# A change to a kernel

A Trainium2 kernel in raw Bass. Each change is traced through the code before it is run; then its result is given, and at the end why.

## The inputs

From the reference program:

~~~python
D_MODEL = 1024
BATCH = 1
SEQ = 1024
DEPTH = 2
DEC_BATCH = 8
DEC_SEQ = 1
PAST_LEN = 1024
PAGE_SIZE = 128
N_EVEN = (DEPTH + 1) // 2
N_ODD = DEPTH // 2
DH_A = 64
H_A = (D_MODEL // 2) // DH_A
H_IDX = 8
D_IDX = 64
TOPK_MAX = 256
QBLK = 128
NUM_BUCKETS = 32
MAX_DISTANCE = 128
H_R = 4
DV_R = (D_MODEL // 2) // H_R
DK_R = DV_R // 2
RET_CHUNK = 128
ROPE_BASE = 10000.0
D_INNER = 2 * D_MODEL
P_SSM = 64
NH_SSM = D_INNER // P_SSM
G_SSM = 8
HPG = NH_SSM // G_SSM
N_STATE = 128
CONV_W = 4
CONV_DIM = D_INNER + 2 * G_SSM * N_STATE
SSD_CHUNK = 128
D_FF = 4 * D_MODEL
EPS = 1e-6
EVEN_SIZES = (H_A * DH_A, H_A * DH_A, H_A * DH_A, H_IDX * D_IDX, D_IDX, H_IDX,
              H_R * DK_R, H_R * DK_R, H_R * DV_R, H_R * DV_R)
EVEN_IN = sum(EVEN_SIZES)
EVEN_OUT = H_A * DH_A + H_R * DV_R
ODD_SIZES = (D_INNER, CONV_DIM, NH_SSM)
ODD_IN = sum(ODD_SIZES)
kernel_name = 'dsa_retention_ssd_hybrid_step'
~~~

The reference program's inputs, by name, type and shape:

~~~text
x_prompt: float32 [1, 1024, 1024]
x_sample: float32 [8, 1, 1024]
cache_k: float32 [1, 80, 128, 8, 64]
cache_v: float32 [1, 80, 128, 8, 64]
cache_idx_k: float32 [1, 80, 128, 64]
state_ret: float32 [1, 8, 4, 64, 128]
state_conv: float32 [1, 8, 3, 4096]
state_ssm: float32 [1, 8, 32, 64, 128]
page_table: int32 [8, 8]
rel_bias: float32 [32, 8]
norm_mix: float32 [2, 1024]
norm_mlp: float32 [2, 1024]
norm_final: float32 [1024]
w_in_even: float32 [1, 1024, 3656]
w_out_even: float32 [1, 1024, 1024]
w_in_odd: float32 [1, 1024, 6176]
conv_w: float32 [1, 4, 4096]
conv_b: float32 [1, 4096]
dt_bias: float32 [1, 32]
a_log: float32 [1, 32]
d_skip: float32 [1, 32]
ssm_norm: float32 [1, 2048]
w_out_odd: float32 [1, 2048, 1024]
w_up: float32 [2, 1024, 4096]
w_down: float32 [2, 4096, 1024]
~~~

## The kernel

This version passes the check below. Parts that the changes do not touch are left out, as marked.

~~~python
from contextlib import ExitStack, contextmanager
import numpy as np
import concourse.bass as bass
from concourse import mybir
F32 = mybir.dt.float32
F32R = mybir.dt.float32r
I32 = mybir.dt.int32
BF16 = mybir.dt.bfloat16
U8 = mybir.dt.uint8
ALU = mybir.AluOpType
ACT = mybir.ActivationFunctionType
AX_X = mybir.AxisListType.X
P = 128
D_MODEL = 1024
KT = D_MODEL // P
SEQ = 1024
NBLK = SEQ // P
NS = 8
TOK = SEQ + NS
# ... lines 20 to 23 left out
DH = 64
# ... lines 25 to 29 left out
DKR = 64
DVR = 128
D_INNER = 2048
PS = 64
NH = 32
G = 8
HPG = NH // G
NST = 128
CW = 4
# ... lines 39 to 45 left out
    def __init__(self, sem, count=0):
        self.sem, self.count, self.reg = sem, count, None
    def value(self):
        return self.count if self.reg is None else self.reg + self.count
    def up(self, ins, by=1):
# ... lines 51 to 117 left out
        self.psum = ctx.enter_context(nc.psum_tensor("psum", [P, 8, 512], F32))
        self.ident = self.take("ident_sb", [P, P])
        self.upto = self.take("upto_sb", [P, P])
        self.ones = self.take("ones_sb", [P, P])
        self.gains = self.take("gains_sb", [P, 5, KT])
        self.eps = self.take("eps_sb", [P, 1])
# ... lines 124 to 142 left out
    def sem(self, name):
        self.names += 1
        sem = self.nc.alloc_semaphore(name=f"{name}_{self.names}")
        self.stage_sems.append(sem)
        return sem
# ... lines 148 to 151 left out
    def hold(self, eng):
        eng.sem_inc(self.s_held[eng.engine], 1)
    def tally(self, name):
        return Tally(self.sem(name))
    def take(self, name, shape, dt=F32):
        n = 2 if dt == BF16 else 4
        for s in shape[1:]:
            n *= s
        self.names += 1
        t = self.nc.alloc_sbuf_tensor_at(f"{name}_{self.names}", shape, dt, offset=self.top)
        self.top += (n + 31) // 32 * 32
        assert self.top <= self.end, (name, self.top, self.end)
        return t
    def bank(self, n, rows=P, cols=512):
        return self.psum[0:rows, n, 0:cols]
    def load_weights(self, sp, u, par, src, width=P, held=False):
# ... lines 168 to 211 left out
    def tile(self, par, t, rows=P):
# ... lines 213 to 228 left out
    B.x_base = B.top
    B.x = B.take("x_sb", [P, KT, TOK])
# ... lines 231 to 320 left out
    B.top = x_end
# ... lines 322 to 324 left out
    def __init__(self, B, gain, width=P, keep=None):
        self.B, self.gain, self.width, self.keep = B, gain, width, keep
# ... lines 327 to 329 left out
        self.rstd = B.take("rstd_sb", [P, TOK])
        B.top = mark
        self.s_rstd, self.s_tmp, self.s_high, self.s_low = (B.sem(n) for n in ("rstd", "normed", "normed_high", "normed_low"))
# ... lines 333 to 344 left out
        B, nc = self.B, self.B.nc
# ... lines 346 to 357 left out
        B, nc = self.B, self.B.nc
# ... lines 359 to 372 left out
        B, nc = self.B, self.B.nc
# ... lines 374 to 388 left out
        B, nc = self.B, self.B.nc
# ... lines 390 to 392 left out
        self.B, self.gain = B, gain
        self.high, self.low = pair if pair else (None, None)
        mark = B.top
        B.top = B.fold_base
        self.sq = B.take("square_sb", [P, TOK])
        self.acc = B.take("square_total_sb", [P, TOK])
        self.rstd = B.take("rstd_sb", [P, TOK])
        B.top = mark
# ... lines 401 to 404 left out
        B, nc = self.B, self.B.nc
# ... lines 406 to 419 left out
        B = self.B
        dve.wait_ge(self.s_high, k + 1)
        B.nc.vector.scalar_tensor_tensor(out=self.low[:, k, :], in0=B.x[:, k, :], scalar=B.gains[:, self.gain, k:k + 1],
                                         in1=self.high[:, k, :].bitcast(F32), op0=ALU.mult,
                                         op1=ALU.subtract).then_inc(self.s_low, 1)
    def first_unit(self, pe, u, width=P):
        B, nc = self.B, self.B.nc
# ... lines 427 to 443 left out
        B, nc = self.B, self.B.nc
# ... lines 445 to 452 left out
        B, nc = self.B, self.B.nc
# ... lines 454 to 463 left out
    def __init__(self, B, layer, norm, pair, U0, after=None):
        self.B, self.norm, self.U0, self.after = B, norm, U0, after
# ... lines 466 to 477 left out
        B = self.B
# ... lines 479 to 489 left out
        B, last = self.B, self.GROUPS - 1
# ... lines 491 to 499 left out
        B, norm, last = self.B, self.norm, self.GROUPS - 1
# ... lines 501 to 535 left out
        B, nc, last = self.B, self.B.nc, self.GROUPS - 1
# ... lines 537 to 583 left out
        B, nc, last = self.B, self.B.nc, self.GROUPS - 1
# ... lines 585 to 619 left out
        self.B, self.fold = B, fold
        mark = B.top
        B.top = B.act_base
        self.rows = B.take("y_rows_sb", [P, NBLK + 1, D_MODEL])
        self.gain = B.take("final_gain_rows_sb", [P, D_MODEL])
        self.rstd = B.take("row_rstd_sb", [P, NBLK + 1])
        B.top = mark
# ... lines 627 to 629 left out
        B, nc = self.B, self.B.nc
# ... lines 631 to 639 left out
    def finish(self, pe):
        B, nc, fold = self.B, self.B.nc, self.fold
        pe.wait_ge(fold.s_sq, KT)
        pe.wait_ge(fold.s_acc, KT - 2)
        for blk in range(NBLK + 1):
            rows = P if blk < NBLK else NS
            c = slice(blk * P, blk * P + rows)
            nc.tensor.matmul(B.psum[0:rows, 2, blk:blk + 1], fold.acc[:, c], B.ones[:, 0:1], start=True, stop=False)
            ins = nc.tensor.matmul(B.psum[0:rows, 2, blk:blk + 1], fold.sq[:, c], B.ones[:, 0:1], start=False, stop=True)
        ins.then_inc(self.s_sum, 1)
        for k in range(KT):
            ins = nc.tensor.transpose(B.psum[0:NS, k // 4, (k % 4) * P:(k % 4 + 1) * P], B.x[:, k, SEQ:TOK], B.ident[:])
        ins.then_inc(self.s_turned, 1)
# ... lines 653 to 658 left out
        B, nc = self.B, self.B.nc
        act.wait_ge(self.s_sum, 1)
        for rows, c in ((P, slice(0, NBLK)), (NS, slice(NBLK, NBLK + 1))):
# ... lines 662 to 664 left out
        for rows, c in ((P, slice(0, NBLK)), (NS, slice(NBLK, NBLK + 1))):
# ... lines 666 to 681 left out
        B = self.B
# ... lines 683 to 695 left out
KEYS_S = PAGES * P + 1
TWO = 32 + HIDX
# ... lines 698 to 710 left out
        self.B = B
# ... lines 712 to 715 left out
        B.bias_rows = B.nc.dram_tensor("bias_rows_scratch", (P, HA, 384), F32, kind="Internal").ap()
# ... lines 717 to 722 left out
        B, nc = self.B, self.B.nc
# ... lines 724 to 729 left out
        B, nc = self.B, self.B.nc
# ... lines 731 to 740 left out
        act.dma_start(self.B.bias_rows, bass.AP(tensor=self.scratch.tensor, offset=0,
                                                ap=[[0, P], [384, HA], [1, 384]])).then_inc(self.s_line, 16)
# ... lines 743 to 746 left out
    B.retention_base = B.top
    B.scores_s = B.take("sample_scores_sb", [NS, KEYS_S + 7])
    B.pages = B.take("page_table_sb", [1, NS * PAGES], I32)
    B.flags = B.nc.alloc_sbuf_tensor_at("flags_sb", [P, 3 * 512 * 4], U8, offset=B.top)
    B.qkv_s = B.take("sample_qkv_rows_sb", [NS, 3, 512])
    B.bias_s = B.take("sample_bias_sb", [P, 2, HA])
    B.even_top = B.top
    B.future = B.take("future_sb", [P, P])
    B.scores = B.take("scores_sb", [P, SCORE_COLS])
# ... lines 756 to 767 left out
    rs = B.take("sample_relu_sb", [TWO, 2, KEYS_S + 7])
# ... lines 769 to 777 left out
    s_small = B.tally("sample_index_ready")
# ... lines 779 to 992 left out
    B.top = mark
class Threshold:
    BITS = 31
    def __init__(self, B, chains, place):
        self.B, self.chains = B, chains
# ... lines 998 to 1005 left out
        for S in chains:
# ... lines 1007 to 1018 left out
    def counts(self, dve, compare):
        for c, S in enumerate(self.chains):
            self.s.up(dve.tensor_scalar(self.flag[c], S, self.at(c), 0.0, compare, ALU.add,
                                        accum_out=self.count[0:S.shape[0], c:c + 1]))
# ... lines 1023 to 1037 left out
        S = self.chains[c]
        rows, n = S.shape
# ... lines 1040 to 1049 left out
class Samples:
# ... lines 1051 to 1060 left out
        self.B = B
# ... lines 1062 to 1075 left out
        B.top = (B.end - 6400) // 64 * 64
        self.bias = B.take("sample_mask_bias_sb", [P, NS, PAGES, HA])
# ... lines 1078 to 1089 left out
        B.top = mark
    def take_ring(self):
        B = self.B
# ... lines 1093 to 1146 left out
        B, nc = self.B, self.B.nc
# ... lines 1148 to 1170 left out
    def probs_dve(self, dve, n):
        B, nc = self.B, self.B.nc
        def step(ins):
            done(dve, ins, self.s_step)
# ... lines 1175 to 1247 left out
        B, nc = self.B, self.B.nc
# ... lines 1249 to 1262 left out
        B, nc = self.B, self.B.nc
# ... lines 1264 to 1269 left out
        B, nc = self.B, self.B.nc
# ... lines 1271 to 1299 left out
    B.qkv = B.take("qkv_sb", [P, 12, TOK])
# ... lines 1301 to 1306 left out
    B.r_scratch = nc.dram_tensor("retention_scratch", (12, P, TOK), F32, kind="Internal").ap()
# ... lines 1308 to 1310 left out
    B.s_spill = s_spill = [B.sem("unit_spilled_even"), B.sem("unit_spilled_odd")]
# ... lines 1312 to 1369 left out
    B.top = mark
def keys_and_values(B, smp):
    nc = B.nc
    B.vn = B.take("v_rows_sb", [P, NBLK, 512])
    B.bias = B.take("bias_sb", [P, HA, 2 * P])
# ... lines 1375 to 1378 left out
    B.s_k, B.s_v = B.sem("k_stored"), B.sem("v_stored")
    steps = [(part, NBLK) for part in range(3)] + [(part, b) for part in (1, 2) for b in range(NBLK)]
# ... lines 1381 to 1444 left out
    B.top = mark
class Rotary:
    FROM = 5 * HA // 2
    def __init__(self, B):
        self.B = B
# ... lines 1450 to 1456 left out
        B = self.B
# ... lines 1458 to 1467 left out
    def dve(self, dve, q):
# ... lines 1469 to 1472 left out
        scale = DKR ** -0.5 if a >= 2 else 1.0
# ... lines 1474 to 1484 left out
def attend(B, smp):
    nc = B.nc
    mark = B.top
    B.rotary = rotary = Rotary(B)
# ... lines 1489 to 1499 left out
    spread = B.take("inverse_spread_sb", [P, 512])
# ... lines 1501 to 1506 left out
        B.sem(x) for x in ("mask_scaled", "near_mask", "logit_products", "far_logits", "logits", "probs", "probs_turned",
                           "probs_copied", "values_weighted", "sum_inverse", "att", "att_high", "att_low"))
# ... lines 1509 to 1533 left out
    with nc.Block() as block:
# ... lines 1535 to 1638 left out
        def _(dve):
            def logits(n):
# ... lines 1641 to 1650 left out
                if far:
                    nc.vector.tensor_tensor_reduce(out=logit[:, n % 3, 0:far], in0=ps[:, 0:far], in1=mask(i)[:, 0:far],
                                                   scale=-DH ** -0.5, scalar=start, op0=ALU.add, op1=ALU.min,
                                                   accum_out=mx[:, n % 3, 0:1]).then_inc(s_far, 1)
                    dve.wait_ge(s_far, n + 1 - 2 * HA)
                    start = mx[:, n % 3, 0:1]
                nc.vector.tensor_tensor_reduce(out=logit[:, n % 3, far:L], in0=ps[:, far:L], in1=near[:, n % NEAR, 0:w],
                                               scale=-DH ** -0.5, scalar=start, op0=ALU.add, op1=ALU.min,
                                               accum_out=mx[:, n % 3, 1:2]).then_inc(s_log, 1)
# ... lines 1660 to 1685 left out
        def _(act):
            def prob(n):
# ... lines 1688 to 1692 left out
                nc.scalar.activation(logit[:, n % 3, 0:L], logit[:, n % 3, 0:L], ACT.Exp, bias=mx[:, n % 3, 1:2], scale=-1.0,
                                     accum_out=total[:, i % 2, h:h + 1]).then_inc(s_prob, 1)
# ... lines 1695 to 1727 left out
    B.top = mark
def retention(B, w_next):
# ... lines 1730 to 1744 left out
    state = B.take("retention_state_sb", [P, 2, 2, P])
# ... lines 1746 to 1990 left out
    B.top = mark
class ProjectAdd:
    def __init__(self, B, w, U0, after):
        self.B, self.w, self.U0, self.after = B, w, U0, after
# ... lines 1995 to 1997 left out
        B, U0 = self.B, self.U0
# ... lines 1999 to 2002 left out
        B, U0 = self.B, self.U0
# ... lines 2004 to 2008 left out
        B, U0 = self.B, self.U0
# ... lines 2010 to 2014 left out
        B, U0 = self.B, self.U0
# ... lines 2016 to 2073 left out
class Steps:
    POOL_K = (0, 2, 4, 6)
    def __init__(self, B, fold, u):
# ... lines 2077 to 2083 stand in the diff
        (self.s_raw, self.s_bias, self.s_soft, self.s_soft_done, self.s_turned, self.s_rows, self.s_values, self.s_ready,
         self.s_sums, self.s_sumc, self.s_exp, self.s_dend, self.s_h, self.s_hc, self.s_ch, self.s_chc) = (B.sem(x) for x in (
# ... lines 2086 to 2088 left out
        self.s_small, self.s_keep = B.sem("small_loaded"), B.sem("x_kept")
# ... lines 2090 to 2093 left out
        B.acs_scratch = B.nc.dram_tensor("decay_sum_scratch", (NH, SEQ), F32, kind="Internal").ap()
# ... lines 2095 to 2118 left out
    def load_small(self, sp):
        B, nc = self.B, self.B.nc
        with nc.allow_non_contiguous_dma("small per-head and per-channel values, once"):
            for n, name in enumerate(("dt_bias", "a_log", "d_skip")):
                sp.dma_start(self.sm[:, n:n + 1], B.i[name].rearrange("o h -> h o")).then_inc(self.s_small, 16)
            for j in range(CW):
# ... lines 2125 to 2131 stand in the diff
            if k == KT - 2:
                B.load_weights(sp, u, self.par, self.w_in[:, :, COL_DT:COL_DT + NH], NH)
            if k == KT - 1:
# ... lines 2135 to 2141 stand in the diff
        self.B.split_high(act, self.u + 1, 1 - self.par)
    def low_first(self, pool):
        self.B.split_low(pool, self.u, self.par, NH)
# ... lines 2145 to 2151 left out
    def store_sums(self, sp):
        sp.wait_ge(self.s_sumc, 2)
        sp.dma_start(self.B.acs_scratch, self.acst[:]).then_inc(self.s_acst, 16)
    def await_stored(self, sp):
        sp.wait_ge(self.s_acst, 16)
# ... lines 2157 to 2163 stand in the diff
        pool.wait_ge(self.s_high, k + 1)
        B.nc.gpsimd.tensor_tensor(B.hl[:, k, :], B.x[:, k, :], B.hh[:, k, :].bitcast(F32),
# ... lines 2166 to 2212 left out
    def act_softplus(self, act):
# ... lines 2214 to 2220 left out
        nc.scalar.activation(self.dtt[:], self.dtt[:], ACT.Exp, scale=-1.0).then_inc(self.s_soft, 1)
        nc.scalar.activation(sm[:, 3:4], sm[:, 1:2], ACT.Exp).then_inc(self.s_soft, 1)
        act.wait_ge(self.s_soft, 3)
        nc.scalar.activation(self.dtt[:], self.dtt[:], ACT.Ln, bias=B.ones[0:NH, 0:1]).then_inc(self.s_soft_done, 1)
# ... lines 2225 to 2231 stand in the diff
        nc.scalar.activation(B.chs[:, :, NS:2 * NS], B.chs[:, :, NS:2 * NS], ACT.Exp).then_inc(self.s_exp, 1)
    def dve_normed(self, dve):
# ... lines 2234 to 2279 left out
    def dve_sums(self, dve):
# ... lines 2281 to 2284 left out
        nc.vector.tensor_copy(B.acs[:], B.psum[:, 5, 0:HC]).then_inc(self.s_sumc, 1)
        nc.vector.tensor_copy(self.tot[:], B.psum[:, 5, HC:2 * HC]).then_inc(self.s_sumc, 1)
        dve.wait_ge(self.s_sumc, 4)
        nc.vector.tensor_tensor(B.dend[:], self.tot[:], B.acs[:], ALU.subtract).then_inc(self.s_sumc, 1)
        dve.wait_ge(self.s_ch, 1)
# ... lines 2290 to 2296 stand in the diff
def mamba_groups(B, nxt, steps):
    nc = B.nc
    mark = B.top
    PAD = CW - 1
    steps.take_lasting()
    pre = B.take("conv_in_sb", [P, 4, PAD + TOK])
    post = B.take("conv_out_sb", [P, 4, TOK])
    z = B.take("z_sb", [P, 2, TOK])
    steps.hrow_base = B.top
    bc = B.take("decay_sum_spread_sb", [P, HPG, SEQ])
    acc = B.take("conv_sum_sb", [P, 2, TOK])
# ... lines 2308 to 2310 left out
    xdt = B.take("x_dt_sb", [P, 2, 256])
    xdec = B.take("x_decayed_sb", [P, 2, 256])
# ... lines 2313 to 2319 stand in the diff
    B.hist = B.take("conv_history_sb", [P, 32, NS * (CW - 1)])
# ... lines 2321 to 2327 stand in the diff
    B.top = steps.hrow_base
    steps.hrow = B.take("history_rows_sb", [NS * (CW - 1), CONV_DIM])
    B.top = B.fold_base
# ... lines 2331 to 2338 stand in the diff
    par = lambda e: (U0 + e) % 2
    w_in = B.i["w_in_odd"][0].rearrange("(k p) n -> p k n", p=P)
    w_pair = lambda c0: w_in[:, :, c0:c0 + G * 256].rearrange("p k (g e m) -> e g p k m", e=2, m=P)
    w_one = lambda c0: w_in[:, :, c0:c0 + G * P].rearrange("p k (g m) -> g p k m", m=P)
# ... lines 2343 to 2353 stand in the diff
    SLOT = {0: [0], 1: [1], 2: [2], 3: [3], 4: [4], 5: [5], 7: [6], 8: [7], 9: [8]}
    def unit(g, e):
# ... lines 2356 to 2361 stand in the diff
        opening()
        if tallies:
            with counted(eng, G - 1, *tallies) as g:
# ... lines 2365 to 2377 left out
    with nc.Block() as block:
        @block.sync
        def _(sp):
# ... lines 2381 to 2391 left out
            def part(g, nx, more):
                if g is not None:
                    sp.wait_ge(S["chunk_y"], g * NBLK)
# ... lines 2395 to 2400 stand in the diff
                    for b in range(NS):
                        sp.dma_start(st[:, b], B.i["state_ssm"][0, b].rearrange("(g c two) q n -> g (two q) c n", g=G, two=2)
                                     [bass.ds(g, 1)].rearrange("o p c n -> p (o c) n")).then_inc(s_st, 16)
# ... lines 2404 to 2408 left out
                if nx is None:
# ... lines 2410 to 2412 left out
                    sp.wait_ge(S["conv_sum"], G * 4)
                    sp.wait_ge(S["conv_rows_turned"], G)
                    nxt.load_x(sp, 0)
                    for e in range(2, 6):
                        nxt.load_unit(sp, e)
                    sp.wait_ge(S["chunk_turned"], G * 8)
                    sp.wait_ge(S["sample_gated"], G)
                    sp.wait_ge(S["diagonal"], G * 2)
                    nxt.load_x(sp, 1)
                    nxt.load_x(sp, 2)
                    nxt.load_unit(sp, 6)
            def ahead(sp):
                for e in range(AHEAD):
                    nxt.load_unit(sp, e)
            rounds_ahead(sp, opening, part, ahead)
        @block.gpsimd
        def _(pool):
# ... lines 2430 to 2440 left out
            def store_conv_rows(g):
                pool.wait_ge(S["conv_rows_kept"], g + 1)
                B.hold(pool)
                for j0, n, c0, w in ((0, 2, g * 256, 256), (2, 1, g * P + D_INNER, P), (3, 1, g * P + (D_INNER + G * NST), P)):
                    src = cst[:, j0:j0 + n, :].rearrange("p j c -> p (j c)")
                    pool.dma_start(B.o["conv_prompt"][0, 0][:, bass.ds(c0, w)], src[0:PAD]).then_inc(s_cout, 16)
                    pool.dma_start(B.o["conv_sample"][0, :, CW - 2, :][:, bass.ds(c0, w)], src[PAD:PAD + NS]).then_inc(s_cout, 16)
            def finish(g):
                pool.wait_ge(S["state_rows"], g + 1)
# ... lines 2450 to 2457 stand in the diff
            def opening():
# ... lines 2459 to 2462 left out
                for e in range(2, 6):
# ... lines 2464 to 2470 stand in the diff
                    pool.wait_ge(S["conv_out"], g * 4 + 4)
                    pool.wait_ge(S["sample_gated"], g)
                    diagonals(2)
                for k in range(9):
# ... lines 2475 to 2481 left out
                    if k < NBLK:
                        n = k
                        await_group(pool, S["rows_copied"], g, NBLK, n + 1)
                        B.hold(pool)
                        nc.gpsimd.tensor_tensor(xdec[:, n % 2, :].rearrange("p (h q) -> p h q", h=HPG),
# ... lines 2487 to 2499 stand in the diff
                            B.hold(pool)
                            nc.gpsimd.tensor_tensor(ste[:].rearrange("p (h q) -> p h q", h=HPG),
                                                    state[:, (n - 1) % 2, :].rearrange("p (h q) -> p h q", h=HPG),
# ... lines 2503 to 2541 left out
        def _(pe):
# ... lines 2543 to 2554 left out
                ins.then_inc(B.s_tile, 1)
# ... lines 2556 to 2562 stand in the diff
                for j in range(3):
                    nc.tensor.transpose(B.psum[:, 3, j * P:(j + 1) * P], post[:, j, c], B.ident[:])
                nc.tensor.matmul(B.psum[:, 3, 384:512], post[:, 2, c], post[:, 3, c], start=True, stop=True).then_inc(S["chunk_turned"], 1)
            def scan(g, n):
                if n == 0:
                    pe.wait_ge(B.s_tile_free, unit(g, 5) * 3 + 9)
                    pe.wait_ge(S["conv_rows_kept"], g + 1)
                await_group(pe, S["scores"], g, NBLK, n + 1)
# ... lines 2571 to 2583 stand in the diff
                                 stop=True).then_inc(S["chunk_state_sum"], 1)
            def spread(g, m):
# ... lines 2586 to 2592 stand in the diff
                ins.then_inc(S["spread"], 1)
            def slot(g, k):
# ... lines 2595 to 2600 left out
                if k == 5:
                    spread(g, 1)
                if k == NBLK:
                    sample_sum(g)
# ... lines 2605 to 2617 stand in the diff
                    ins = nc.tensor.transpose(B.psum[0:PAD + NS, 5, j * P:(j + 1) * P], pre[:, j, SEQ:SEQ + PAD + NS], B.ident[:])
# ... lines 2619 to 2640 left out
            def closing(g):
# ... lines 2642 to 2647 left out
                nxt.tile(pe, 1, 0)
                nxt.tile(pe, 1, 1)
                slot(g, 4)
                nxt.tile(pe, 1, 2)
                nxt.tile(pe, 2, 0)
                slot(g, 5)
                nxt.tile(pe, 2, 1)
                nxt.tile(pe, 2, 2)
                slot(g, 6)
                nxt.tile(pe, 3, 0)
                slot(g, 7)
                nxt.tile(pe, 3, 1)
                slot(g, 8)
                nxt.tile(pe, 3, 2)
# ... lines 2662 to 2669 stand in the diff
                    closing(g)
# ... lines 2671 to 2678 left out
                for i in range(5):
                    if nx is not None:
# ... lines 2681 to 2689 stand in the diff
                    pe.wait_ge(S["state"], g * 8 + 8)
# ... lines 2691 to 2693 left out
        def _(act):
# ... lines 2695 to 2712 left out
            def slot(g, k):
                if k == 0:
                    decays(g, 0)
                if k < NBLK:
                    n = k
                    await_group(act, S["chunk_turned"], g, NBLK, n + 1)
                    await_group(act, S["cb_masked"], g, NBLK, n + 1)
                    if n >= 2:
                        await_group(act, S["chunk_state_sum"], g, NBLK, n - 1)
                        await_group(act, S["x_dt"], g, NBLK, n - 1)
                        await_group(act, S["x_d"], g, NBLK, n - 1)
# ... lines 2724 to 2741 stand in the diff
            def opening():
# ... lines 2743 to 2760 left out
            def part(g, nx, more):
# ... lines 2762 to 2765 left out
                for i in range(12):
# ... lines 2767 to 2770 left out
                    if g is not None:
                        for k in SLOT.get(i, []):
                            slot(g, k)
                            if nx is None:
                                for j in {0: (0, 1, 2, 3), 1: (4, 5, 6, 7)}.get(k, ()):
                                    nxt.make_high(act, j)
                                if k in (3, 5, 6):
# ... lines 2778 to 2797 stand in the diff
                        act.wait_ge(S["chunk_turned"], g * 8 + 8)
                        act.wait_ge(S["sample_gated"], g + 1)
                    silu(nx, 0)
                for i in range(6):
                    if nx is not None:
                        if i == 0:
# ... lines 2804 to 2813 stand in the diff
                        silu(nx, {1: 1, 3: 2, 5: 3}[i])
# ... lines 2815 to 2819 left out
        def _(dve):
            def step(ins):
                done(dve, ins, s_dv)
            def scores(g, n):
# ... lines 2824 to 2829 left out
                await_group(dve, S["exps"], g, NBLK, n + 1)
                await_group(dve, S["cb_masked"], g, NBLK, n + 1)
                e = bc[:, :, n * P:(n + 1) * P]
                await_group(dve, S["x_dt"], g, NBLK, n + 1)
                nc.vector.tensor_tensor(e, e, cbm[:, n % 2, :].unsqueeze(1).to_broadcast([P, HPG, P]), ALU.mult).then_inc(S["scores"], 1)
# ... lines 2835 to 2864 stand in the diff
                ins.then_inc(S["outer"], 1)
            def sample_y(g):
                await_group(dve, S["spread"], g, 2, 2)
                dve.wait_ge(S["sample_state"], g + 1)
                for c in range(2):
                    step(nc.vector.tensor_tensor(tmp[:, c], B.psum[:, 6:8, :].rearrange("p a (b n) -> p (a b) n", b=4),
                                                 st[:, :, c, :], ALU.mult))
# ... lines 2872 to 2889 stand in the diff
            def channel(nx, j):
# ... lines 2891 to 2907 left out
            def opening():
# ... lines 2909 to 2923 left out
                convolve(0, 3)
# ... lines 2925 to 2930 stand in the diff
                if g is not None:
                    for k in range(9):
                        if k < NBLK:
                            scores(g, k)
                        if nx is None:
                            for e, t in {3: ((0, 0), (0, 1), (0, 2)), 4: ((1, 0), (1, 1)), 5: ((1, 2), (2, 0)),
                                         6: ((2, 1), (2, 2))}.get(k, ()):
                                nxt.add(dve, e, t, t)
                        if k >= 1:
                            gate(g, k - 1)
# ... lines 2941 to 2969 stand in the diff
            part(G - 1, None)
    B.unit += 6 * G
    B.top = mark
class ProjectOdd:
# ... lines 2974 to 2997 left out
    def high_weights(self, act, n):
        self.B.split_high(act, self.U0 + n, self.par(n))
# ... lines 3000 to 3203 left out
~~~

## The check

Each version is built for the chip and then run in the instruction-level simulator with its race detector on. The run must end, and the outputs must be finite and agree with the reference within bounds. A version can fail by a data race, a semaphore race, a deadlock, NaN or inf, wrong values, a read of memory that it has not written, or a refusal by the build. The simulator fills memory that was never written with NaN and refuses most reads of bytes that still belong to an earlier tile. The race detector takes semaphore waits and drains, with what follows from them, as order. Queue order serves between TensorE's matmuls and transposes, except in the row-tile case below; on another engine it does not order a compute instruction's write after an earlier compute instruction's read, whatever the distance. It also counts as data races, when nothing orders them, two engines on one PSUM bank and 32-partition quadrant, reads included; two matmuls from different row tiles of one tiling mode into one bank and quadrant; and two Pool instructions in which different Q7 cores both read or both write the same 16 partitions, the cores being counted from each operand's start partition. A wait on an engine's compute instruction covers its earlier compute instructions. Most reads of SBUF or PSUM bytes last written under another tensor's name are refused, padding included.

## Change 1, to the kernel above

~~~diff
--- before.py
+++ after.py
@@ -2077,7 +2077,6 @@
         self.B, self.fold, self.u, self.par = B, fold, u, u % 2
         B.cw = B.take("conv_weights_sb", [P, 32, CW + 1])
         B.nw = B.take("ssm_norm_sb", [P, 16])
-        B.dskip = B.take("d_skip_sb", [P, NH])
         self.sm = B.take("head_values_sb", [NH, 4])
         self.small_top = B.top
         self.w_in = B.i["w_in_odd"][0].rearrange("(k p) n -> p k n", p=P)
@@ -2125,7 +2124,6 @@
                 sp.dma_start(B.cw[:, :, j], B.i["conv_w"][0, j].rearrange("(c p) -> p c", p=P)).then_inc(self.s_small, 16)
             sp.dma_start(B.cw[:, :, CW], B.i["conv_b"][0].rearrange("(c p) -> p c", p=P)).then_inc(self.s_small, 16)
             sp.dma_start(B.nw[:], B.i["ssm_norm"][0].rearrange("(c p) -> p c", p=P)).then_inc(self.s_small, 16)
-            sp.dma_start(B.dskip[:], B.i["d_skip"].to_broadcast([P, NH])).then_inc(self.s_small, 16)
     def keep_x(self, sp):
         B, u = self.B, self.u
         for k in range(KT):
@@ -2135,7 +2133,7 @@
                 B.load_weights(sp, u + 1, 1 - self.par, self.w_in[:, :, COL_X:COL_X + P])
             sp.wait_ge(B.s_tile_free, (u - KT + k) * 3 + 9)
             sp.dma_start(B.x_scratch[:, k, :], B.x[:, k, :]).then_inc(self.s_keep, 16)
-        sp.wait_ge(self.s_small, 16 * 10)
+        sp.wait_ge(self.s_small, 16 * 9)
     def high_first(self, act):
         self.B.split_high(act, self.u, self.par, NH)
     def high_second(self, act):
@@ -2157,7 +2155,7 @@
         sp.wait_ge(self.s_shift, 16)
         sp.wait_ge(self.s_hc, 2)
         sp.wait_ge(self.s_chc, 2)
-        sp.wait_ge(self.s_exp, 4)
+        sp.wait_ge(self.s_exp, 3)
         sp.wait_ge(self.s_dend, 1)
     def pool_low(self, pool, k):
         B = self.B
@@ -2225,7 +2223,6 @@
     def act_decays(self, act):
         B, nc = self.B, self.B.nc
         act.wait_ge(self.s_sumc, 5)
-        nc.scalar.activation(B.eacs[:], B.acs[:], ACT.Exp).then_inc(self.s_exp, 1)
         nc.scalar.activation(B.etot[:], self.tot[:], ACT.Exp).then_inc(self.s_exp, 1)
         nc.scalar.activation(B.dend[:], B.dend[:], ACT.Exp).then_inc(self.s_exp, 1)
         act.wait_ge(self.s_chc, 2)
@@ -2290,7 +2287,7 @@
         nc.vector.tensor_copy(B.chs[:].rearrange("p c n -> p (c n)"), B.psum[:, 3, 0:16 * 17]).then_inc(self.s_chc, 2)
     def dve_decay(self, dve):
         B, nc = self.B, self.B.nc
-        dve.wait_ge(self.s_exp, 4)
+        dve.wait_ge(self.s_exp, 3)
         nc.vector.tensor_tensor(B.dend[:], B.dend[:], B.dt[:], ALU.mult).then_inc(self.s_dend, 1)
         dve.wait_ge(self.s_dend, 1)
         dve.wait_ge(self.s_acst, 16)
@@ -2313,7 +2310,8 @@
     xd = B.take("x_d_sb", [P, 2, 256])
     cbm = B.take("cb_masked_sb", [P, 2, P])
     yb = B.take("y_sb", [P, 256])
-    gz = B.take("gated_rows_sb", [P, NBLK, 256])
+    es = B.take("row_decay_spread_sb", [P, 2, SEQ])
+    rs = es[:].rearrange("p j c -> p (j c)")[:, 0:TOK]
     st = B.take("sample_ssm_state_sb", [P, NS, 2, P])
     assert B.top <= steps.small_top, (B.top, steps.small_top)
     B.top = steps.small_top
@@ -2321,7 +2319,6 @@
     early = B.top
     dg = B.take("diagonals_sb", [P, NS, P])
     sml = B.take("sample_small_sb", [P, 8, 16])
-    ss = B.take("square_sums_sb", [P, NBLK + NS])
     assert B.top <= B.fold_base, (B.top, B.fold_base)
     B.top = early
     steps.raw = B.take("dt_raw_sb", [NH, TOK])
@@ -2331,8 +2328,7 @@
     gst = B.take("gated_sb", [P, 2, TOK])
     state = B.take("scan_state_sb", [P, 2, 256])
     ste = B.take("scan_state_decayed_sb", [P, 256])
-    B.eacs = B.take("decay_rows_sb", [P, NBLK * NH])
-    cst = gz[0:PAD + NS, 0:2, :].rearrange("p n (j c) -> p (n j) c", j=2)
+    cst = acc[0:PAD + NS, 0, 0:512].rearrange("p (j c) -> p j c", j=4)
     sst = xd[:, 0, :].rearrange("p (c n) -> p c n", c=2)
     B.g_scratch = nc.dram_tensor("gated_scratch", (16, P, TOK), F32, kind="Internal").ap()
     U0 = B.unit
@@ -2343,11 +2339,13 @@
     w_of = [w_pair(COL_X)[0], w_pair(COL_X)[1], w_one(COL_B), w_one(COL_C), w_pair(COL_Z)[0], w_pair(COL_Z)[1]]
     names = ("conv_sum", "conv_out", "chunk_turned", "chunk_y", "chunk_state_sum", "rows_copied", "differences",
              "exps", "cb_masked", "scores", "x_dt", "x_decayed", "x_d", "state_decayed", "state", "gated",
-             "square_sums", "rstd", "gated_scaled", "gated_turned", "gated_stored_col", "diagonal", "spread", "outer",
+             "squares", "squares_added", "square_sums", "square_sums_log", "rstd", "gated_scaled", "row_decay",
+             "diagonal", "spread", "outer",
              "sample_state", "sample_gated", "sample_sum", "conv_rows_turned", "conv_rows_kept", "state_turned",
-             "state_rows", "pad_set", "sample_scaled", "sample_decayed", "sample_mean", "column_half")
+             "state_rows", "pad_set", "sample_decayed", "sample_mean")
     S = {n: B.sem(n) for n in names}
     s_bc, s_st, s_sto = B.sem("spread_loaded"), B.sem("sample_ssm_loaded"), B.sem("sample_ssm_stored")
+    s_es = B.sem("row_decay_loaded")
     s_gout, s_cout, s_sout = B.sem("gated_stored"), B.sem("conv_rows_stored"), B.sem("state_stored")
     nxt.s_gated_stored, nxt.s_state_stored = s_gout, s_sout
     s_dv = B.tally("vector_step")
@@ -2356,6 +2354,8 @@
         return g * 6 + (U0 + e)
     def await_group(eng, sem, g, per, n):
         eng.wait_ge(sem, g * per + n)
+    def tiles(a):
+        return a.rearrange("p (j c) -> p j c", j=2)
     def head_cols(a, g, n):
         return a[:, bass.ds(g * HPG + n * NH, HPG)]
     def rounds(eng, opening, part, *tallies):
@@ -2395,6 +2395,12 @@
                     B.hold(sp)
                     sp.dma_start(bc[:], bass.AP(tensor=B.acs_scratch.tensor, offset=g * (HPG * SEQ),
                                                 ap=[[0, P], [SEQ, HPG], [1, SEQ]])).then_inc(s_bc, 16)
+                    sp.wait_ge(S["gated_scaled"], g * 2)
+                    sp.wait_ge(S["conv_rows_kept"], g + 1)
+                    B.hold(sp)
+                    for two in range(2):
+                        sp.dma_start(es[64 * two:64 * two + 64], bass.AP(tensor=B.acs_scratch.tensor, offset=g * (HPG * SEQ) + two * SEQ,
+                                                                         ap=[[0, 64], [2 * SEQ, 2], [1, SEQ]])).then_inc(s_es, 16)
                     sp.wait_ge(s_sto, g * (16 * NS))
                     sp.wait_ge(S["sample_gated"], g)
                     B.hold(sp)
@@ -2450,8 +2456,7 @@
                 B.hold(pool)
                 pool.dma_start(B.o["ssm_prompt"][0, 0].rearrange("(g c two) q n -> g (two q) c n", g=G, two=2)
                                [bass.ds(g, 1)].rearrange("o p c n -> p (o c) n"), sst).then_inc(s_sout, 16)
-                pool.wait_ge(S["gated_stored_col"], g * 8 + 8)
-                pool.wait_ge(S["sample_scaled"], g + 1)
+                pool.wait_ge(S["gated_scaled"], g * 2 + 2)
                 B.hold(pool)
                 pool.dma_start(B.g_scratch.rearrange("(g e) p c -> g p e c", e=2)[bass.ds(g, 1)].rearrange("o p e c -> p (o e) c"),
                                gst[:]).then_inc(s_gout, 16)
@@ -2464,7 +2469,7 @@
                     B.split_low(pool, unit(0, e), par(e), pieces=2)
                 B.split_low(pool, unit(1, 0), par(0), pieces=2)
                 pool.wait_ge(steps.s_dend, 1)
-                pool.wait_ge(steps.s_exp, 4)
+                pool.wait_ge(steps.s_exp, 3)
             def part(g, nx, more):
                 splits = [] if nx is None else [1, 2, 3]
                 if g is not None:
@@ -2487,13 +2492,12 @@
                                                 rows[:, n % 2, 0:256].rearrange("p (h q) -> p h q", h=HPG),
                                                 head_cols(B.dend, g, n).unsqueeze(2).to_broadcast([P, HPG, PS]),
                                                 ALU.mult).then_inc(S["x_decayed"], 1)
-                        await_group(pool, S["square_sums"], g, NBLK, max(n - 1, 0))
+                        await_group(pool, S["gated"], g, NBLK, max(n - 1, 0))
                         if n == 0:
                             pool.wait_ge(s_sout, g * 16)
                         B.hold(pool)
-                        nc.gpsimd.tensor_tensor(xd[:, n % 2, :].rearrange("p (h q) -> p h q", h=HPG),
-                                                rows[:, n % 2, 0:256].rearrange("p (h q) -> p h q", h=HPG),
-                                                B.dskip[:, bass.ds(g * HPG, HPG)].unsqueeze(2).to_broadcast([P, HPG, PS]),
+                        nc.gpsimd.tensor_tensor(tiles(xd[:, n % 2, :]), post[:, 0:2, n * P:(n + 1) * P],
+                                                B.chs[:, bass.ds(g * 2, 2), 2 * NS:2 * NS + 1].to_broadcast([P, 2, P]),
                                                 ALU.mult).then_inc(S["x_d"], 1)
                         if n >= 1:
                             await_group(pool, S["state"], g, NBLK, n)
@@ -2556,7 +2560,7 @@
             def turn(g, n):
                 if n == 0:
                     pe.wait_ge(S["conv_out"], g * 4 + 4)
-                    pe.wait_ge(S["gated_stored_col"], g * 8)
+                    pe.wait_ge(S["square_sums_log"], g * 2)
                 await_group(pe, S["rows_copied"], g, NBLK, n)
                 await_group(pe, S["cb_masked"], g, NBLK, n)
                 c = slice(n * P, (n + 1) * P)
@@ -2571,13 +2575,13 @@
                 await_group(pe, S["gated"], g, NBLK, n)
                 await_group(pe, S["state"], g, NBLK, n)
                 c = slice(n * P, (n + 1) * P)
-                for j in range(2):
-                    nc.tensor.transpose(B.psum[:, 5, 256 + j * P:256 + (j + 1) * P], z[:, j, c], B.ident[:])
                 for h in range(HPG):
-                    ins = nc.tensor.matmul(B.psum[:, 4, h * PS:(h + 1) * PS], bc[:, h, c], xdt[:, n % 2, h * PS:(h + 1) * PS],
+                    e, j = 64 * (h % 2), h // 2
+                    ins = nc.tensor.matmul(B.psum[e:e + 64, 4, j * P:(j + 1) * P], xdt[:, n % 2, h * PS:(h + 1) * PS], bc[:, h, c],
                                            start=True, stop=True)
-                if n >= 1:
-                    ins = nc.tensor.matmul(B.psum[:, 4, 256:512], post[:, 3, c], state[:, (n - 1) % 2, :], start=True, stop=True)
+                for j in range(2) if n >= 1 else ():
+                    ins = nc.tensor.matmul(B.psum[:, 4, 256 + j * P:256 + (j + 1) * P], state[:, (n - 1) % 2, j * P:(j + 1) * P],
+                                           post[:, 3, c], start=True, stop=True)
                 ins.then_inc(S["chunk_y"], 1)
                 await_group(pe, S["x_decayed"], g, NBLK, n + 1)
                 nc.tensor.matmul(B.psum[:, 5, 0:256], rows[:, n % 2, 256:384], xdec[:, n % 2, :], start=True,
@@ -2586,7 +2590,7 @@
                 await_group(pe, S["diagonal"], g, 2, m + 1)
                 if m == 0:
                     pe.wait_ge(S["state_rows"], g)
-                    pe.wait_ge(S["sample_scaled"], g)
+                    pe.wait_ge(S["sample_mean"], g)
                 for a in range(2):
                     ins = nc.tensor.matmul(B.psum[:, 6 + a, :], B.ones[:],
                                            dg[:, 4 * a:4 * a + 4, :].rearrange("p b n -> p (b n)"), start=True, stop=True)
@@ -2605,13 +2609,12 @@
             def sample_sum(g):
                 pe.wait_ge(S["sample_gated"], g + 1)
                 nc.tensor.matmul(B.psum[:, 6, 0:16], B.ones[:], sml[:, 3, :], start=True, stop=True).then_inc(S["sample_sum"], 1)
-            def finish(g, n):
-                pe.wait_ge(S["gated_scaled"], g * 8 + n + 1)
-                if n >= 2:
-                    pe.wait_ge(S["gated_stored_col"], g * 8 + n - 1)
-                for j in range(2):
-                    ins = nc.tensor.transpose(B.psum[:, 3 + n % 2, j * P:(j + 1) * P], gz[:, n, j * P:(j + 1) * P], B.ident[:])
-                ins.then_inc(S["gated_turned"], 1)
+            def sum_squares(g):
+                pe.wait_ge(S["squares_added"], g * 8 + 8)
+                pe.wait_ge(S["gated"], g * 8 + 8)
+                for a in range(2):
+                    ins = nc.tensor.matmul(B.psum[:, 3 + a, :], B.ones[:], z[:, 0, a * 512:(a + 1) * 512], start=True, stop=True)
+                ins.then_inc(S["square_sums"], 1)
             def turn_conv_rows(nx):
                 pe.wait_ge(B.s_tile_free, unit(nx, 3) * 3 + 9)
                 for j in range(4):
@@ -2662,8 +2665,7 @@
                 nxt.tile(pe, 4, 0)
                 turn_state(g)
                 nxt.tile(pe, 4, 1)
-                for n in range(NBLK):
-                    finish(g, n)
+                sum_squares(g)
                 nxt.tile(pe, 4, 2)
             def part(g, nx):
                 if nx is None:
@@ -2681,9 +2683,7 @@
                         tile(nx, 4 + (i + 1) // 3, (i + 1) % 3)
                     if g is not None and i == 0:
                         turn_state(g)
-                    if g is not None:
-                        for n in ((0, 1), (2, 3), (4, 5), (6, 7), ())[i]:
-                            finish(g, n)
+                        sum_squares(g)
                 if nx is not None:
                     pe.wait_ge(S["chunk_state_sum"], g * 8 + 8)
                     pe.wait_ge(S["gated"], g * 8 + 8)
@@ -2724,18 +2724,27 @@
                     nc.scalar.copy(rows[:, n % 2, :], B.psum[:, 3, 0:384]).then_inc(S["rows_copied"], 1)
                     if n + 1 < NBLK:
                         decays(g, n + 1)
+                    if n >= 1:
+                        row_decay(g, n)
                 if k >= 2:
                     square(g, k - 2)
+            def row_decay(g, n):
+                if n == 1:
+                    act.wait_ge(s_es, g * 32 + 32)
+                e = es[:, :, n * P:(n + 1) * P]
+                nc.scalar.activation(e, e, ACT.Exp).then_inc(S["row_decay"], 1)
             def square(g, n):
                 await_group(act, S["gated"], g, NBLK, n + 1)
-                nc.scalar.activation(xd[:, n % 2, :], gz[:, n, :], ACT.Square, accum_out=ss[:, n:n + 1]).then_inc(S["square_sums"], 1)
-            def finish(g, n):
-                act.wait_ge(S["gated_turned"], g * 8 + n + 1)
-                B.hold(act)
-                for e in range(2):
-                    nc.scalar.activation(gst[:, e, n * P:(n + 1) * P], B.psum[:, 3 + n % 2, e * P:(e + 1) * P], ACT.Copy,
-                                         scale=B.nw[:, bass.ds(g * 2 + e, 1)]).then_inc(
-                        S["gated_stored_col"] if e == 1 else S["column_half"], 1)
+                c = slice(n * P, (n + 1) * P)
+                nc.scalar.activation(z[:, :, c], gst[:, :, c], ACT.Square).then_inc(S["squares"], 1)
+            def normalize(g):
+                act.wait_ge(S["square_sums"], g + 1)
+                act.wait_ge(S["sample_mean"], g + 1)
+                nc.scalar.activation(rs[:, SEQ:TOK], rs[:, SEQ:TOK], ACT.Ln, bias=B.eps[:, 0:1], scale=1.0 / 256).then_inc(S["square_sums_log"], 1)
+                nc.scalar.activation(rs[:, 0:SEQ].rearrange("p (a c) -> p a c", a=2), B.psum[:, 3:5, :], ACT.Ln, bias=B.eps[:, 0:1],
+                                     scale=1.0 / 256).then_inc(S["square_sums_log"], 1)
+                act.wait_ge(S["square_sums_log"], g * 2 + 2)
+                nc.scalar.activation(rs, rs, ACT.Exp, scale=-0.5).then_inc(S["rstd"], 1)
             def silu(nx, j):
                 act.wait_ge(S["conv_sum"], nx * 4 + j + 1)
                 nc.scalar.activation(post[:, j, :], acc[:, j % 2, :], ACT.Silu).then_inc(S["conv_out"], 1)
@@ -2778,20 +2787,9 @@
                                     nxt.high_weights(act, {3: 2, 5: 3, 6: 4}[k])
                 if g is not None:
                     square(g, NBLK - 1)
-                    act.wait_ge(S["square_sums"], g * 8 + 8)
-                    act.wait_ge(S["sample_mean"], g + 1)
-                    nc.scalar.activation(ss[:], ss[:], ACT.Ln, bias=B.eps[:, 0:1], scale=1.0 / 256).then_inc(S["rstd"], 1)
-                    act.wait_ge(S["rstd"], g * 2 + 1)
-                    nc.scalar.activation(ss[:], ss[:], ACT.Exp, scale=-0.5).then_inc(S["rstd"], 1)
-                    act.wait_ge(S["rstd"], g * 2 + 2)
-                    act.wait_ge(s_gout, g * 16)
-                    for n in range(NBLK):
-                        nc.scalar.activation(gz[:, n, :], gz[:, n, :], ACT.Copy, scale=ss[:, n:n + 1]).then_inc(S["gated_scaled"], 1)
                 if nx is None:
-                    for n in range(NBLK):
-                        finish(g, n)
-                        if n == 3:
-                            nxt.high_weights(act, 5)
+                    normalize(g)
+                    nxt.high_weights(act, 5)
                     return
                 if nx is not None:
                     if g is not None:
@@ -2804,10 +2802,11 @@
                             B.split_high(act, unit(nx, 5), par(5))
                         if i == 3 and more:
                             B.split_high(act, unit(nx + 1, 0), par(0))
+                        if i == 0 and g is not None:
+                            act.wait_ge(S["square_sums"], g + 1)
                         evacuate(nx, 4 + i // 3, i % 3)
-                    if g is not None and 1 <= i <= 4:
-                        finish(g, 2 * i - 2)
-                        finish(g, 2 * i - 1)
+                    if g is not None and i == 0:
+                        normalize(g)
                     if nx is not None and i in (1, 3, 5):
                         if i == 3 and g is not None:
                             act.wait_ge(S["chunk_state_sum"], g * 8 + 8)
@@ -2835,30 +2834,33 @@
             def gate(g, n):
                 await_group(dve, S["chunk_state_sum"], g, NBLK, n + 1)
                 if n == 0:
-                    dve.wait_ge(S["gated_turned"], g * 8)
-                    dve.wait_ge(s_cout, g * 96 + 96)
+                    dve.wait_ge(s_gout, g * 16)
                     nc.vector.tensor_copy(state[:, 0, :], B.psum[:, 5, 0:256]).then_inc(S["state"], 1)
                 else:
                     await_group(dve, S["state_decayed"], g, NBLK - 1, n)
                     nc.vector.tensor_tensor(state[:, n % 2, :], ste[:], B.psum[:, 5, 0:256], ALU.add).then_inc(S["state"], 1)
                 await_group(dve, S["x_d"], g, NBLK, n + 1)
-                y = yb[:]
-                x_d = xd[:, n % 2, :]
-                step(nc.vector.tensor_tensor(x_d, x_d, B.psum[:, 4, 0:256], ALU.add))
+                c = slice(n * P, (n + 1) * P)
+                y, x_d = tiles(yb[:]), tiles(xd[:, n % 2, :])
+                step(nc.vector.tensor_tensor(x_d, x_d, tiles(B.psum[:, 4, 0:256]), ALU.add))
                 if n >= 1:
-                    step(nc.vector.tensor_tensor(y.rearrange("p (h q) -> p h q", h=HPG),
-                                                 B.psum[:, 4, 256:512].rearrange("p (h q) -> p h q", h=HPG),
-                                                 head_cols(B.eacs, g, n).unsqueeze(2).to_broadcast([P, HPG, PS]), ALU.mult))
+                    await_group(dve, S["row_decay"], g, NBLK - 1, n)
+                    step(nc.vector.tensor_tensor(y, tiles(B.psum[:, 4, 256:512]), es[:, :, c], ALU.mult))
                     step(nc.vector.tensor_tensor(y, y, x_d, ALU.add))
                     x_d = y
-                nc.vector.tensor_tensor(gz[:, n, :], x_d, B.psum[:, 5, 256:512], ALU.mult).then_inc(S["gated"], 1)
+                nc.vector.tensor_tensor(gst[:, :, c], x_d, z[:, :, c], ALU.mult).then_inc(S["gated"], 1)
                 await_group(dve, S["gated"], g, NBLK, n + 1)
+            def add_squares(g, n):
+                await_group(dve, S["squares"], g, NBLK, n + 1)
+                c = slice(n * P, (n + 1) * P)
+                nc.vector.tensor_tensor(z[:, 0, c], z[:, 0, c], z[:, 1, c], ALU.add).then_inc(S["squares_added"], 1)
             xs = post[:, 0:2, SEQ:TOK]
             small = lambda i: sml[:, i, :].rearrange("p (c b) -> p c b", c=2)
             def outer(g):
                 dve.wait_ge(S["conv_out"], g * 4 + 4)
                 step(nc.vector.tensor_tensor(small(0), xs, B.chs[:, bass.ds(g * 2, 2), 0:NS], ALU.mult))
                 await_group(dve, S["spread"], g, 2, 1)
+                dve.wait_ge(s_cout, g * 96 + 96)
                 for c in range(2):
                     ins = nc.vector.tensor_tensor(tmp[:, c], B.psum[:, 6:8, :].rearrange("p a (b n) -> p (a b) n", b=4),
                                                   small(0)[:, c, :].unsqueeze(2).to_broadcast([P, NS, P]), ALU.mult)
@@ -2872,18 +2874,17 @@
                 step(nc.vector.tensor_reduce(small(1), tmp, AX_X, ALU.add))
                 step(nc.vector.tensor_tensor(small(0), xs, B.chs[:, bass.ds(g * 2, 2), 2 * NS:2 * NS + 1].to_broadcast([P, 2, NS]), ALU.mult))
                 step(nc.vector.tensor_tensor(small(1), small(1), small(0), ALU.add))
-                step(nc.vector.tensor_tensor(small(2), small(1), z[:, :, SEQ:TOK], ALU.mult))
-                nc.vector.tensor_tensor(small(3), small(2), small(2), ALU.mult).then_inc(S["sample_gated"], 1)
+                step(nc.vector.tensor_tensor(gst[:, :, SEQ:TOK], small(1), z[:, :, SEQ:TOK], ALU.mult))
+                nc.vector.tensor_tensor(small(3), gst[:, :, SEQ:TOK], gst[:, :, SEQ:TOK], ALU.mult).then_inc(S["sample_gated"], 1)
             def sample_mean(g):
                 dve.wait_ge(S["sample_sum"], g + 1)
                 step(nc.vector.tensor_copy(sml[:, 5, :], B.psum[:, 6, 0:16]))
-                nc.vector.tensor_tensor(ss[:, NBLK:], sml[:, 5, 0:8], sml[:, 5, 8:16], ALU.add).then_inc(S["sample_mean"], 1)
-            def sample_norm(g):
-                dve.wait_ge(S["rstd"], g * 2 + 2)
-                step(nc.vector.tensor_tensor(small(2), small(2), ss[:, NBLK:].unsqueeze(1).to_broadcast([P, 2, NS]), ALU.mult))
-                dve.wait_ge(s_gout, g * 16)
-                nc.vector.tensor_tensor(gst[:, :, SEQ:TOK], small(2), B.nw[:, bass.ds(g * 2, 2)].unsqueeze(2)
-                                        .to_broadcast([P, 2, NS]), ALU.mult).then_inc(S["sample_scaled"], 1)
+                nc.vector.tensor_tensor(rs[:, SEQ:TOK], sml[:, 5, 0:8], sml[:, 5, 8:16], ALU.add).then_inc(S["sample_mean"], 1)
+            def scale(g):
+                dve.wait_ge(S["rstd"], g + 1)
+                for j in range(2):
+                    nc.vector.scalar_tensor_tensor(out=gst[:, j, :], in0=gst[:, j, :], scalar=B.nw[:, bass.ds(g * 2 + j, 1)], in1=rs,
+                                                   op0=ALU.mult, op1=ALU.mult).then_inc(S["gated_scaled"], 1)
                 dve.wait_ge(S["state_turned"], g + 1)
                 dve.wait_ge(s_sout, g * 16)
                 nc.vector.tensor_copy(sst, B.psum[:, 7, 0:256].rearrange("p (c n) -> p c n", c=2)).then_inc(S["state_rows"], 1)
@@ -2925,6 +2926,7 @@
                 keep_conv_rows(0)
             def keep_conv_rows(nx):
                 dve.wait_ge(S["conv_rows_turned"], nx + 1)
+                dve.wait_ge(S["conv_out"], nx * 4 + 3)
                 nc.vector.tensor_copy(cst, B.psum[0:PAD + NS, 5, :].rearrange("p (j c) -> p j c", j=4)).then_inc(S["conv_rows_kept"], 1)
                 dve.wait_ge(S["conv_rows_kept"], nx + 1)
             def part(g, nx):
@@ -2941,29 +2943,32 @@
                         if nx is None:
                             for i in {0: (0, 1, 2, 3), 1: (4, 5, 6, 7)}.get(k, ()):
                                 nxt.make_low(dve, i)
+                        if k >= 3:
+                            add_squares(g, k - 3)
                         if k == 2:
                             outer(g)
                         if k == 5:
                             sample_y(g)
+                    add_squares(g, NBLK - 2)
+                    add_squares(g, NBLK - 1)
                     sample_mean(g)
                     if nx is None:
                         nxt.add_unit_beside(dve, 3)
                     if nx is not None:
                         for j in range(2):
                             convolve(nx, j)
-                    sample_norm(g)
+                    scale(g)
                     dve.wait_ge(S["sample_gated"], g + 1)
                     dve.wait_ge(S["sample_state"], g + 1)
                 if nx is not None:
                     for j in range(2, 4):
                         convolve(nx, j)
-                    dve.wait_ge(S["gated_turned"], g * 8 + 8)
                     keep_conv_rows(nx)
             first = s_dv.count
             opening()
             n_first = s_dv.count - first
             CONV = 4 * (2 + 3 + 2)
-            SCAN = (NBLK - 1) * 3 + 1 + 1 + 6 + 2
+            SCAN = (NBLK - 1) * 3 + 1 + 1 + 6 + 1
             assert n_first == CONV, (n_first, CONV)
             with counted(dve, G - 1, (s_dv, CONV + SCAN)) as g:
                 part(g, g + 1)
~~~

### Trace

1. Hunks in order.
- Steps: `dskip` and its DMA go; `s_small` 10 to 9; the `eacs` Exp goes; `s_exp` 4 to 3 in three places.
- mamba_groups: `gz`, `ss`, `eacs` go; `es` [P,2,SEQ] and its view `rs` arrive; `cst` moves into `acc[:,0,0:512]`; semaphores change.
- sync: two `es` DMAs. pool: `finish` waits `gated_scaled`; `x_d` reads `post` and `chs`.
- PE: y built as [channel, time] in bank 4; no z transposes; `sum_squares` into banks 3 and 4.
- ACT: `row_decay`, `square` into `z`, `normalize`.
- DVE: `gate` writes `gst`; `add_squares`, `scale`; the `s_cout` wait moves to `outer`; `keep_conv_rows` waits `conv_out`; SCAN drops one.

2. Counts. Small DMAs: 3 + 4 (CW) + 1 + 1 = 9, so `16 * 9` is met. `s_exp` increments: etot, dend, chs = 3, matching the three changed waits. Waits on either semaphore in left-out lines cannot be checked. `s_dv`: gate gives 1 + 7·3 = 22, outer 1, sample_y 2+1+1+1+1 = 6, sample_mean 1, scale 0. The formula is 21+1+1+6+1 = 30, equal.

3. Space. `es` is 2·1024·4 = 8192 bytes, as `gz` was (8·256·4). Everything else shrinks; `small_top` falls by `dskip`'s 128 bytes, so only the assert against it gets tighter, by that much.

4. Is the new y right? For h=3: e=64, j=1; lhsT `xdt` [128 s, 64 q], rhs `bc[:,3,c]` [128 s, 128 t], output partitions 64:128, columns 128:256. That is channel-major y, matching `post`'s layout. K=128 everywhere, so only column tiles differ, not row tiles. Each matmul is start and stop at once; a later start clears bits, not data (the Trainium skill, PSUM page), so nothing is lost. The state term is `state` [N, 128 channels] transposed times C [N, t]: right. `chunk_y` increments on the last `ins`, for n=0 as well.

5. Row decay. `es[64*two...]` reads offset `g*HPG*SEQ + two*SEQ`, step `2*SEQ` over j: head 2j+two, the channel order of step 4. The values are the same sums that `bc` takes. Exp without scale matches the removed `eacs`. The two DMAs give 32 per group, and ACT waits `g * 32 + 32` at n=1. Block 0 is never exponentiated, and gate 0 does not read it.

6. `rs` over `es`: is anything overwritten early? `rs[:,SEQ:TOK]` is `es[:,1,0:8]`, in block 0, which nobody reads. DVE writes it in `sample_mean`, after waiting `row_decay`, whose ACT side waited on `s_es`, so the DMA is ordered. ACT writes `es[:,0,:]` after `square_sums`, which PE gives after `gated` g*8+8, so all gate reads are over. The next load waits `gated_scaled` g*2, after DVE's last read of `rs`. One tensor name throughout.

7. `z`. Gate n reads `z[:,:,c]`; ACT overwrites it after `gated`; DVE adds after `squares`; PE reads after `squares_added` g*8+8. ACT waits `square_sums` g+1 before `evacuate(nx,4,0)`. The sample columns are read in `sample_y`, and ACT waits `sample_gated` g+1 before silu(nx,0), ahead of that evacuation. Closed.

8. `gst`. Gate 0 waits `s_gout` g*16, so the previous store is done. ACT's read in `square` precedes DVE's in-place `scale` through `squares`. DVE's own read of the sample columns for `small(3)` needs more than queue order: `sample_gated`, PE `sample_sum`, the DVE wait in `sample_mean` give it. `B.nw[:, ...]` is a legal [P,1] scalar. Pool stores after `gated_scaled` g*2+2.

9. Pool `x_d`. `post` is written by then: the pool waits `conv_out` g*4+4 at the start of the part. Column `2*NS` of `chs` is the D value `sample_y` multiplies x by, ready through `s_exp` 3. Rewriting `xd[:, n%2]` waits `gated` n-1, i.e. blocks through n-2, the slot's last user. For n=0 it is all of the previous group plus `s_sout`. silu(nx,0) rewrites `post` after ACT's `gated` waits, which follow `x_d`.

10. PSUM. `sum_squares` writes bank 3: its last readers, the row copy and the mask, precede `gated` 7 through `x_decayed` and `scores`. Bank 4 was last read in gates, also before `gated` 8. ACT's Ln reads banks 3 and 4; the next `turn` n=0 waits `square_sums_log` g*2, and bank 4's next write comes later in PE order. Spread m=0 now waits `sample_mean`, which follows DVE's read of bank 6; `state_rows` covers bank 7.

11. `cst` in `acc`. Does silu j=2 still read `acc[:,0]`? `keep_conv_rows` waits `conv_out` nx*4+3, so silu 2 is done; silu 3 uses `acc[:,1]`. The rows stay until the six DMAs (96) land; `outer` waits `g * 96 + 96` before writing `tmp`, and the next convolution comes after it. The definition of `tmp` is left out.

12. Deadlock, middle group. DVE at k=3 needs square 0 from ACT slot 2. Scores 3 already needs the decays issued in that slot, so nothing deeper is required of ACT. At k=8 it needs square 5, in slot 7. After the loop squares 6 and 7 need ACT slots through i=11, whose evacuations need PE tiles of units 0 to 3. silu(nx,0) comes after square 7, and convolve(nx,0) after `add_squares` 7: no cycle. PE at i=0 issues tile (4,1), needing the evacuation of (3,1) done at i=10, then `turn_state`, then `sum_squares`. ACT's `evacuate(nx,4,0)` waits on exactly that, and `normalize` next gets `sample_mean`, which DVE issued earlier. `scale` follows, then convolve 2.

13. Deadlock, sync and last group. The `es` load for g waits on `scale(g-1)` and `keep_conv_rows(g)`, both in the previous DVE part. These need ACT through i=3, where `split_high(unit(nx+1,0))` needs a weight load; sync's placement of that load is left out, though its part takes `more`. At the end, DVE reaches `add_unit_beside(3)` after `sample_mean`, which needs slot 8, issued before tile (4,0). Tile (4,1) needs (3,1) added, and then `sum_squares` feeds `normalize` and `scale`. It drains.

14. Normalisation. Ones times `gst0²+gst1²` sums 256 channels; Ln with 1/256 and eps, then Exp of -0.5, gives the inverse root; PSUM is written here by PE only. The sample part receives the same sum through `sml[:,5]`. Both Ln increments precede the Exp wait g*2+2.

15. Weighing. No certain fault was found. The riskiest new access is `rs` written over `es`, closed by `pe.wait_ge(S["gated"], g * 8 + 8)` before `square_sums` and by `sp.wait_ge(S["gated_scaled"], g * 2)` before the reload. What remains is a left-out wait on `s_exp` or the sync order, which would show as a deadlock. The forecast is a pass.

Verdict before the run: it passes the check (chance of passing: 82 in 100).

### Result

The version failed with a data race.

~~~text
RaceCondition: Single-core race (core 0)
WRITE(x_sb_20_59) without proper synchronization with prior op READ(conv_out_sb_312_11132) which is Pool instruction #791, but this WRITE is only synchronized with Pool instructions through #789. The current op is SDMA packets on HWDGE queue of SP (qSPDynamicHW) engines 0,1,2,3,4,5,6,7,8,9,10,11,12,13,14,15 (#502 on engine 0).
Prior Instruction I-12070 :  PL TensorTensor out=[dt.float32@x_d_sb_326_11146_set:[[512, 128], [1, 256]]] in=[dt.float32@conv_out_sb_312_11132_set+768:[[4128, 128], [1032, 2], [1, 128]], dt.float32@sample_channel_values_sb_310_11130_set+254:[[272, 128], [17, 2], [0, 128]]] op=AluOpType.mult  update:S[x_d_351]++1
Current Instruction I-11418 :  SP DMACopy out=[dt.float32@x_sb_20_59_set+6192:[[8256, 128], [1, 2064]]] in=[dt.float32@x_scratch_set+6192:[[8256, 128], [1, 2064]]] queue=qSPDynamicHW mode=Copy oob_is_err=True cce_op=AluOpType.bypass single_packet=False ant_dge_precooked=True  update:S[x_part_2_304]+=16
~~~

## Trying a fix

SP DMA I-11418, `nxt.load_x(sp, 2)`, writes x_sb from element 6192, over bytes of `post`. Pool #791, I-12070, reads `post[:, 0:2, n * P:(n + 1) * P]` at offset 768: block 6, for `x_d`. SP is ordered only through Pool #789. In the last part it waits on `chunk_turned`, `sample_gated` and `diagonal`; none covers `x_d` of blocks 6 and 7. The change set this off when Pool began reading `post` instead of `rows`; trace step 9 follows the rewrite by `silu`, not the reload of x. The repair must hold the load until all `G * NBLK` products are done. Part 1 likely ends before element 6192, below row 0's block 6, and earlier blocks are ordered through #789, so the wait belongs before part 2 only.

~~~diff
--- before.py
+++ after.py
@@ -2426,4 +2426,5 @@
                     sp.wait_ge(S["diagonal"], G * 2)
                     nxt.load_x(sp, 1)
+                    sp.wait_ge(S["x_d"], G * NBLK)
                     nxt.load_x(sp, 2)
                     nxt.load_unit(sp, 6)
~~~

The wait for the final `x_d` count orders both late Pool reads before the DMA. It adds no increment and no space. Block 7's product needs `gated` through block 5, and the DVE adds before that concern units 0 to 2, so slices 6 and 7 and weight unit 6 are likely not needed first. The remaining risks are the left-out placement of part 1 and another overlap that this race hid, so a pass is likely but not certain. Chance of passing: 82 in 100.

The patched version passed the check.

The run confirms that the wait orders the late `x_d` reads before part 2's DMA; the patched version was not run on a chip. The patch cures the fault. It gives up part 2's overlap with the last products and holds `load_unit(sp, 6)` behind it. Where part 1 ends was guessed from left-out lines; in the passing run the race detector reported no race on part 1.

## Why change 1 failed

The check's rule decides: semaphore waits, with what follows from them, are order, and by the message SP's old waits reached only through Pool #789. That covers `x_d` of block 5, which comes before block 6's `x_decayed` and `x_d` (#791), but not `x_d` of blocks 6 and 7. Before the change that product read `rows`, so the reload had no such reader to cover. A chip can be harmed: the Trainium skill's architecture page calls unsynced concurrent access to the same memory a real hazard (not run).

The trace in hindsight. Step 9 went wrong. It noted that Pool `x_d` now reads `post`, checked when `post` is first ready, and took `silu(nx,0)` as the later writer: "silu(nx,0) rewrites `post` after ACT's `gated` waits". In the last group there is no `nx`, so that silu does not run. Step 13 walked the end for deadlock and did not visit SP's branch at `if nx is None:`, where `nxt.load_x(sp, 1)` and `nxt.load_x(sp, 2)` stand. Step 15 was wrong to forecast a pass and to say that what remained "would show as a deadlock": SP's missing wait showed as a data race.

The printed code gave the clue. `keep_x` saves `B.x` to `B.x_scratch`, and the reload waits on `chunk_turned` and `sample_gated`, whose producers read `post`. No wait printed there named `x_d`, so a reader should have asked what orders its last blocks. The patched version names it. The counts in step 2 hold on recounting.

To carry over. When an instruction's operand moves to another buffer, find every later writer of that memory, including the reload in the last trip, and check that its waits reach the new reader's last read of the bytes it writes.
